# A change to a kernel

A Trainium2 kernel in raw Bass. Each change is traced through the code before it is run; then its result is given, and at the end why.

## The inputs

From the reference program:

~~~python
D_MODEL = 1024
BATCH = 1
SEQ = 2048
DEPTH = 1
GRID_W = 64
CTX_LEN = 256
MIX_W = D_MODEL
HEAD_DIM = 64
GDN_W = MIX_W // 2
HGRN_W = MIX_W - GDN_W
GDN_HEADS = GDN_W // HEAD_DIM
HGRN_HEADS = HGRN_W // HEAD_DIM
CONV_W = 3
CHUNK = 64
D_FF = 4 * D_MODEL
N_MOD = 6
EPS = 1e-6
LB_FLOOR = 1e-30
IN_SIZES = (3 * GDN_W, GDN_W, 4 * GDN_HEADS, HGRN_W, HGRN_W, HGRN_W, HGRN_W, HGRN_W)
N_IN = 4 * GDN_W + 4 * GDN_HEADS + 5 * HGRN_W
kernel_name = 'hybrid_gdn_hgrn2_prefix_dit'
_drawn_inputs = setup_inputs
def setup_inputs(seed: int = 0) -> dict:
    key = jax.random.key(seed)
    ks = jax.random.split(key, 20)
    nrm = lambda k, shape, s: jax.random.normal(k, shape, jnp.float32) * s
    x = nrm(ks[0], (BATCH, SEQ, D_MODEL), 1.0)
    c = nrm(ks[1], (BATCH, D_MODEL), 1.0)
    ctx = nrm(ks[2], (BATCH, CTX_LEN, D_MODEL), 1.0)
    c_ctx = nrm(ks[3], (D_MODEL,), 1.0)
    w_mod = nrm(ks[4], (DEPTH, D_MODEL, N_MOD * D_MODEL), D_MODEL ** -0.5)
    b_mod = nrm(ks[5], (DEPTH, N_MOD * D_MODEL), 0.02)
    norm1_g = 1.0 + nrm(ks[6], (DEPTH, D_MODEL), 0.05)
    norm2_g = 1.0 + nrm(ks[7], (DEPTH, D_MODEL), 0.05)
    w_in = nrm(ks[8], (DEPTH, D_MODEL, N_IN), D_MODEL ** -0.5)
    conv_w = nrm(ks[9], (DEPTH, CONV_W, 3 * GDN_W), CONV_W ** -0.5)
    a_log = jnp.log(jax.random.uniform(ks[10], (DEPTH, 2, GDN_HEADS), jnp.float32, 1.0, 16.0))
    dt_bias = jnp.log(jnp.expm1(jax.random.uniform(ks[11], (DEPTH, 2, GDN_HEADS), jnp.float32, 1e-3, 1e-1)))
    gdn_norm_g = 1.0 + nrm(ks[12], (DEPTH, HEAD_DIM), 0.05)
    hgrn_norm_g = 1.0 + nrm(ks[13], (DEPTH, HEAD_DIM), 0.05)
    lb_logits = nrm(ks[14], (DEPTH, 2, HGRN_W), 0.5)
    w_out = nrm(ks[15], (DEPTH, MIX_W, D_MODEL), MIX_W ** -0.5)
    w_mlp1 = nrm(ks[16], (DEPTH, D_MODEL, D_FF), D_MODEL ** -0.5)
    w_mlp2 = nrm(ks[17], (DEPTH, D_FF, D_MODEL), D_FF ** -0.5)
    final_g = 1.0 + nrm(ks[18], (D_MODEL,), 0.05)
    return {'x': x, 'c': c, 'ctx': ctx, 'c_ctx': c_ctx, 'w_mod': w_mod, 'b_mod': b_mod,
            'norm1_g': norm1_g, 'norm2_g': norm2_g, 'w_in': w_in, 'conv_w': conv_w,
            'a_log': a_log, 'dt_bias': dt_bias, 'gdn_norm_g': gdn_norm_g, 'hgrn_norm_g': hgrn_norm_g,
            'lb_logits': lb_logits, 'w_out': w_out, 'w_mlp1': w_mlp1, 'w_mlp2': w_mlp2, 'final_g': final_g}
def setup_inputs(seed=0):
    import zlib
    import numpy as np
    out = dict(_drawn_inputs(seed))
    spreads = {}
    factors = {'ctx': 6.992, 'c_ctx': 5.646, 'gdn_norm_g': 3.738, 'hgrn_norm_g': 4.815}
    for name, (base, spread) in spreads.items():
        noise = np.random.default_rng([zlib.crc32(name.encode()), seed]).standard_normal(out[name].shape)
        drawn = base * np.exp(spread * noise) if base else spread * noise
        out[name] = __import__('jax').numpy.asarray(drawn.astype(out[name].dtype))
    for name, factor in factors.items():
        out[name] = (out[name] * factor).astype(out[name].dtype)
    return out
~~~

## The kernel

This version passes the check below. Parts that the changes do not touch are left out, as marked.

~~~python
from contextlib import ExitStack
import numpy as np
import concourse.bass as bass
from concourse import mybir
from concourse.alu_op_type import AluOpType as ALU
F32 = mybir.dt.float32
F32R = mybir.dt.float32r
I32 = mybir.dt.int32
ACT = mybir.ActivationFunctionType
AX_X = mybir.AxisListType.X
ds = bass.ds
P = 128
# ... lines 13 to 17 left out
HEADS = 8
# ... lines 19 to 21 left out
CH = 64
# ... lines 23 to 29 left out
TB = 512
# ... lines 31 to 35 left out
K_INCL, K_EYE, K_L1T, K_LV, K_SEL, K_LAST = 3, 4, 5, 6, 16, 18
K_PAIR = 20
# ... lines 38 to 75 left out
def phase_front(nc, e):
# ... lines 77 to 80 left out
    with nc.cleanup_on_exit(), ExitStack() as ctx:
        def sb(n, s, dt=F32):
            return ctx.enter_context(nc.sbuf_tensor(n, s, dt))
        def sem(n):
            return nc.alloc_semaphore(name="n_" + n)
# ... lines 86 to 94 left out
        pt = ctx.enter_context(nc.psum_tensor("n_pt", [P, 3, 512], F32))
# ... lines 96 to 112 left out
        turned, copied, u_ready, hi_ready, lo_ready = sem("turned"), sem("copied"), sem("u"), sem("hi"), sem("lo")
# ... lines 114 to 119 left out
        with nc.Block() as block:
# ... lines 121 to 159 left out
            def _(pe):
# ... lines 161 to 166 left out
                def turn(b, k):
                    g = 8 * b + k
                    if g >= 3:
                        pe.wait_ge(copied, g - 2)
                    for a in range(BLOCKS[b][0]):
                        if k == 0:
                            tile_in(pe, b, a)
                        last = nc.tensor.transpose(pt[:, g % 3, a * P:(a + 1) * P],
                                                   x_tile(b, a)[:, k // 4, k % 4 * P:(k % 4 + 1) * P], e.ident)
                    last.then_inc(turned, 1)
# ... lines 177 to 273 left out
            def _(dve):
# ... lines 275 to 303 left out
                def inverse(b):
                    t, n = T0[b], BLOCKS[b][0]
                    dve.wait_ge(root, b + 1)
                    dve.reciprocal(rs[:, t:t + n], rs[:, t:t + n]).then_inc(inv, 1)
                    dve.wait_ge(inv, b + 1)
                    if b:
                        dve.wait_ge(bc_ready, b)
                    for a in range(n):
                        last = dve.tensor_scalar(diag[:, a, :], e.ident, rs[:, t + a:t + a + 1], None, ALU.mult)
                    last.then_inc(diag_ready, 1)
# ... lines 314 to 365 left out
def phase_project(nc, e):
    with ExitStack() as ctx:
        def sb(n, s, dt=F32):
            return ctx.enter_context(nc.sbuf_tensor(n, s, dt))
        def sem(n):
            return ctx.enter_context(nc.semaphore(n))
# ... lines 372 to 403 left out
        AL = TB + CTX // 4
# ... lines 405 to 443 left out
        with nc.Block() as block:
# ... lines 445 to 584 left out
            def _(act):
                def split(q, n_in, groups, m=P):
# ... lines 587 to 589 left out
                    nc.scalar.activation(whi[:, q, :, 0:m], raw[:, q, :, 0:m], ACT.Copy).then_inc(w_hi, 1)
                act.wait_ge(w_in[0], 16)
                nc.scalar.activation(whi[:, 0].rearrange("p k (q r) -> p k q r", q=4),
                                     raw[:, 0, :, 0:AB_W].unsqueeze(2).to_broadcast([P, KT, 4, AB_W]), ACT.Copy).then_inc(w_hi, 1)
                split(1, 16, None)
                for j, (bank, _, _, _, lat) in enumerate(FULL):
                    act.wait_ge(group_full, j + 1)
                    for q in (range(4) if lat is None else (lat,)):
                        r = slice(32 * q, 32 * q + 32)
                        src = pg[r, bank, CH * q:CH * (q + 1)] if lat is None else pg[r, bank, :]
                        to = slice(TB, AL) if lat is None else slice(0, TB)
# ... lines 601 to 611 left out
                def begin(m, j):
# ... lines 613 to 619 left out
                    nc.scalar.activation(yrow[m % 2][:, at:at + w], pg[:, bank, 0:w], ACT.Copy, scale=tap(m, 1)).then_inc(begun, 1)
# ... lines 621 to 664 left out
                def one_kind(kind, col, has, b):
                    bl = blocks_of(has)
                    n = len(bl)
                    with act.Fori(0, TILES // 2) as i:
                        for u in range(2):
# ... lines 670 to 674 left out
                            for j, (bank, w, at, _, lat) in enumerate(bl):
# ... lines 676 to 692 left out
                                f = {"ga": ACT.Silu, "hq": ACT.Silu, "hv": ACT.Copy}.get(kind, ACT.Sigmoid)
# ... lines 694 to 703 left out
            def _(dve):
# ... lines 705 to 709 left out
                dve.tensor_tensor(wlo[:, 0].rearrange("p k (q r) -> p k q r", q=4),
                                  raw[:, 0, :, 0:AB_W].unsqueeze(2).to_broadcast([P, KT, 4, AB_W]),
# ... lines 712 to 724 left out
                dve.memset(m[:, 0:AL:CH], 0.0).then_inc(ab_d, 1)
# ... lines 726 to 728 left out
                dve.memset(m[:, 0:AL:CH], 1.0).then_inc(ab_d, 1)
                dve.memset(m[:, CH - 1:AL:CH], 0.0).then_inc(ab_d, 1)
# ... lines 731 to 800 left out
def at(i, n0, per, c):
    return n0 * per + c if i is None else i * per + (n0 * per + c)
def context_rows(eng, e, n):
    src = {"f": e.shf, "k": e.shk, "v": e.shv}[n]
    eng.dma_start(e.c_rows[n], src[:, :, 0:CTX].rearrange("h p t -> p h t")).then_inc(e.c_in[n], 16)
def context_scans(dve, e, first, end):
    f, sc = e.c_rows["f"], e.c_s
    one = e.ones[0:HD, 0:C2 - 1], e.ones[HD:P, 0:C2 - 1]
    for j in range(first, end):
# ... lines 810 to 812 left out
        last = dve.tensor_tensor_scan(sc[HD:P, h, a + 1:b], f[HD:P, h, a:b - 1], one[1], 1.0, ALU.mult, ALU.mult)
    last.then_inc(e.c_scanned, end - first)
def context_decays(dve, e):
# ... lines 816 to 819 left out
    for c in range(NC2):
        for lo, edge in ((0, c * C2), (HD, (c + 1) * C2 - 1)):
            last = dve.tensor_tensor(e.gtot[lo:lo + HD, c, :], sc[lo:lo + HD, :, edge], f[lo:lo + HD, :, edge], ALU.mult)
# ... lines 823 to 831 left out
        for n, src in (("f", e.shf), ("k", e.shk)):
# ... lines 833 to 835 left out
def phase_gdn(nc, e):
    with nc.cleanup_on_exit(), ExitStack() as ctx:
        def sb(n, s, dt=F32):
            return ctx.enter_context(nc.sbuf_tensor(n, s, dt))
        def sem(n):
            return nc.alloc_semaphore(name=n)
        W = [2, PAIRS, CH]
        msk = sb("g_msk", [P, K_PAIR + 1 - K_INCL, P])
# ... lines 844 to 846 left out
        kqa, kvb, qb = sb("g_kqa", [P, 2, 2, PAIRS, CH]), sb("g_kvb", [P, 2, 2, PAIRS, CH]), sb("g_qb", [P, *W])
        grow = sb("g_grow", [P, *W])
        cola, colb, glb = sb("g_cola", [P, 3, 2, PAIRS]), sb("g_colb", [P, 3, 2, PAIRS]), sb("g_glb", [P, 2, PAIRS])
        dd, ee, ei, c1, c1e, c2 = (sb("g_" + n, [P, *W]) for n in ("dd", "ee", "ei", "c1", "c1e", "c2"))
        nn, nn2, tt, tt2, amb = (sb("g_" + n, [P, *W]) for n in ("nn", "nn2", "tt", "tt2", "amb"))
        am = [sb(f"g_am{p}", [P, *W]) for p in range(2)]
        txs, txs2 = sb("g_txs", [P, 2, *W]), sb("g_txs2", [P, 2, *W])
        kd, z, vn, o1, o, s, s1 = (sb("g_" + n, [P, *W]) for n in ("kd", "z", "vn", "o1", "o", "s", "s1"))
        carry = sb("g_carry", [1, 8])
        pa, pc, pb, pd = (ctx.enter_context(nc.psum_tensor("g_p" + n, [P, 2, *W], F32)) for n in "acbd")
        const_in, rows_in, turned, prep, prep_a = (sem("g_" + n) for n in ("const", "rows_in", "turned", "prep", "prep_a"))
        kqa_in, kvb_in, qb_in, grow_in, o_out, go = (sem("g_" + n) for n in ("kqa_in", "kvb_in", "qb_in", "grow_in", "oout", "go"))
# ... lines 859 to 864 stand in the diff
        nn2_ready, tt2_ready, amb_ready = sem("g_nn2"), sem("g_tt2"), sem("g_amb")
        z_half, z_ready, o1_ready, o_ready, s_ready = sem("g_zh"), sem("g_z"), sem("g_o1"), sem("g_o"), sem("g_s")
# ... lines 867 to 869 left out
        def slot(k):
            return msk[:, k - K_INCL, :]
        def wide(k):
# ... lines 873 to 880 stand in the diff
            return slice(h * HD, (h + 1) * HD)
        def sources_first(t):
            return t.rearrange("p g (k b) t -> p k g b t", k=2)
        def steps(eng, first, body):
            first()
# ... lines 886 to 890 left out
        def steps_by_two(eng, first, body):
            first()
# ... lines 893 to 904 left out
        with nc.Block() as block:
            @block.sync
            def _(sp):
                prime(sp, o_out)
                def load_rows(i, n):
                    for g in range(2):
                        v = e.sgam[g][ds(chunks(i, n)[g], 1)].rearrange("c (a h) t -> h c a t", h=2)
                        for h in range(2):
                            sp.dma_start(grow[h * HD:(h + 1) * HD, g:g + 1],
                                         v[h].unsqueeze(0).to_broadcast([HD, 1, PAIRS, CH])).then_inc(grow_in, 16)
# ... lines 915 to 932 left out
                def first():
# ... lines 934 to 961 left out
                first()
# ... lines 963 to 975 left out
            def _(pe):
                def to_tokens(out, l, r, straight=True):
                    for g in range(2):
                        for w in range(2):
                            for b in range(2):
                                for h in range(2):
                                    y = w if straight else w ^ h
                                    last = nc.tensor.matmul(out(halves(h), b, 2 * g + y), l(halves(b), g, 2 * w + h),
                                                            r(halves(b), g, 2 * w + h), start=True, stop=True)
                    return last
                def to_channels(out, l, r):
                    for g in range(2):
                        for w in range(2):
                            for b in range(2):
                                for h in range(2):
                                    last = nc.tensor.matmul(out(halves(b), h, 2 * g + w), l(halves(h), g, 2 * w + b),
                                                            r(halves(h), g, 2 * w + b), start=True, stop=True)
                    return last
                def turn(out, x, swap=0):
                    for g in range(2):
                        for w in range(2):
                            for b in range(2):
                                for y in range(2):
                                    last = nc.tensor.matmul(out(halves(y ^ swap & w), b, 2 * g + w), x(halves(b), g, 2 * w + y),
                                                            e.ident[halves(b), halves(b)], start=True, stop=True)
                    return last
                def across(out, l, r):
                    for g in range(2):
                        for b in range(2):
                            for w in range(2):
                                for h in range(2):
                                    last = nc.tensor.matmul(out(halves(h ^ w), h, 2 * g + b), l(halves(h), g, 2 * w + b),
                                                            r(halves(h), g, 2 * w + b), start=True, stop=True)
                    return last
# ... lines 1010 to 1018 left out
                def keyed(out, l, r):
# ... lines 1020 to 1024 left out
                                    last = nc.tensor.matmul(out(halves(b), x, 2 * g + w), l(halves(x), g, 2 * w + b),
                                                            r(halves(x), h, 2 * g + b), start=True, stop=True)
# ... lines 1027 to 1038 stand in the diff
                    for _ in range(n):
                        nc.tensor.matmul(pd[:, 0].rearrange("p w a t -> p (w a t)")[:, 0:3 * P], e.ident, e.cst[:, :, :],
                                         start=True, stop=True)
                def first():
                    warm(4)
                    pe.wait_ge(rows_in, 16 * 8)
                    for j in range(8):
                        last = nc.tensor.transpose(
                            (pa, pc)[j // 4][:, 0].rearrange("p w a t -> p (w a t)")[:, 72 * (j % 4):72 * (j % 4) + 72],
                            rows[:, j, :], e.ident[0:72, 0:72])
                    last.then_inc(turned, 1)
# ... lines 1050 to 1052 left out
                    tot = pa[:, 1].rearrange("p w a t -> p (w a t)")
                    for d in range(2):
                        nc.tensor.matmul(tot[:, 144 * d:144 * d + 144], slot(K_SEL + d), colq[:, Q_GAM, :, d, :], start=True, stop=True)
                    nc.tensor.matmul(pc[:, 1].rearrange("p w a t -> p (w a t)")[:, 0:288], slot(K_PAIR),
                                     colq[:, Q_BETA], start=True, stop=True)
                    for d in range(2):
                        for h in range(2):
                            n = 2 * d + h
                            for b in range(2):
                                last = nc.tensor.matmul(
                                    pb[halves(b), 0].rearrange("p w a t -> p (w a t)")[:, 72 * n:72 * n + 72],
                                    slot(K_LAST + d)[:, halves(h)], colq[:, Q_GAM, :, d, b::2], start=True, stop=True)
                    last.then_inc(turned, 1)
# ... lines 1066 to 1070 left out
                def gram(i, n):
                    pe.wait_ge(kqa_in, at(i, n, 32, 32))
                    if i is not None or n:
                        pe.wait_ge(tx_ready, at(i, n, 3, 0))
                        pe.wait_ge(tx_rest, at(i, n, 3, 0))
                    pe.sem_inc(go, 1)
                    to_tokens(side(pa, 0), chan(kqa, 0), chan(kqa, 0))
                    to_tokens(side(pa, 1), chan(kqa, 0), chan(kqa, 1)).then_inc(kkq_done, 1)
                def body(i, n, a, c, pre):
                    m = n - 1
                    def product(l):
                        if l == 0:
                            pe.wait_ge(tt_init, at(i, n, 1, 1))
                            pe.wait_ge(am_ready, at(i, n, 1, 1))
# ... lines 1085 to 1114 stand in the diff
                        turn(side(pd, 0), chan(kvb, 0), 1)
                        turn(side(pb, 1), chan(kvb, 1)).then_inc(kv_turned, 1)
                    def ks():
# ... lines 1118 to 1120 left out
                        to_tokens(side(pb, 0), chan(kvb, 0), of_state).then_inc(ks_done, 1)
                    def qs():
                        pe.wait_ge(z_ready, at(i, m, 1, 1))
                        pe.wait_ge(qb_in, at(i, m, 32, 32))
                        pe.sem_inc(go, 1)
                        to_tokens(side(pd, 0), tile(qb), of_state, False).then_inc(qs_done, 1)
# ... lines 1127 to 1133 stand in the diff
                        keyed(side(pd, 1), tile(kd), tile(vn)).then_inc(kdvn_done, 1)
                    def amvn():
# ... lines 1136 to 1138 left out
                        back(side(pb, 0), tile(amb), tile(vn)).then_inc(amvn_done, 1)
# ... lines 1140 to 1178 left out
                first()
# ... lines 1180 to 1184 left out
            def _(act):
# ... lines 1186 to 1194 left out
                def first():
                    act.dma_start(msk[:, :, :], e.consts[:, K_INCL:K_PAIR + 1, :]).then_inc(const_in, 16)
                    for g in range(2):
# ... lines 1198 to 1203 stand in the diff
                            n = 2 * d + h
                            at_w = slice(2 * d + 1, 2 * d + 5, 3) if h else slice(2 * d, 2 * d + 6, 5)
                            src = pb[:, 0].rearrange("p w a t -> p (w a t)")[:, 72 * n:72 * n + 72].rearrange("p (c w) -> p c w", w=2)
# ... lines 1207 to 1218 left out
                    last.then_inc(prep_a, 1)
                def body(i, n, a, c, pre):
# ... lines 1221 to 1230 stand in the diff
                            act.wait_ge(amvn_done, at(i, n, 1, 0))
                        src = am[n % 2]
                        nc.scalar.activation(amb[:, :, 0:2, :], src[:, :, 0:2, :], ACT.Copy)
                        nc.scalar.activation(amb[halves(1), :, 2:4, :], src[halves(0), :, 2:4, :], ACT.Copy)
                        nc.scalar.activation(amb[halves(0), :, 2:4, :], src[halves(1), :, 2:4, :], ACT.Copy).then_inc(amb_ready, 1)
                    def hand_nn():
                        act.wait_ge(nn_ready, at(i, n, 1, 1))
                        if c:
                            act.wait_ge(tx2_done, at(i, m, 2, 2))
                        nc.scalar.activation(nn2[:, :, :, :], nn[:, :, :, :], ACT.Copy).then_inc(nn2_ready, 1)
                    def hand_tt():
                        act.wait_ge(pred_done, at(i, n, 2, 2))
                        if c:
                            act.wait_ge(tz_done, at(i, m, 1, 1))
                        nc.scalar.activation(tt2[:, :, :, :], tt[:, :, :, :], ACT.Copy).then_inc(tt2_ready, 1)
# ... lines 1246 to 1262 left out
                steps_by_two(act, first, body)
            @block.gpsimd
            def _(pool):
# ... lines 1266 to 1273 left out
                def seeds(i, n):
                    nc.gpsimd.tensor_tensor(c2[:, :, :, :], wide(K_EYE), col(cola[:, Q_BETA]), ALU.mult).then_inc(c_ready, 1)
                    nc.gpsimd.tensor_tensor(c1[:, :, :, :], wide(K_L1T), col(cola[:, Q_CN]), ALU.mult).then_inc(c_half, 1)
                def masked(i, n):
                    pool.wait_ge(c_half, at(i, n, 1, 1))
                    pool.wait_ge(exp_ready, at(i, n, 1, 1))
                    nc.gpsimd.tensor_tensor(c1e[:, :, :, :], c1[:, :, :, :], ee[:, :, :, :], ALU.mult).then_inc(c1e_ready, 1)
                    if i is not None or n:
                        pool.wait_ge(am_ready, at(i, n, 1, 0))
                    nc.gpsimd.tensor_tensor(ei[:, :, :, :], ee[:, :, :, :], wide(K_INCL), ALU.mult).then_inc(ei_ready, 1)
                def take_colb(i, n):
                    st = i + n if i is not None else n
                    nc.gpsimd.tensor_copy(colb[:, :, :, :].unsqueeze(2), colq[:, Q_KDEC:Q_REST, ds(st, 1)])
                    nc.gpsimd.tensor_copy(glb[:, :, :].rearrange("p g (o s) -> p o (g s)", o=1),
# ... lines 1288 to 1293 stand in the diff
                    seeds(None, 0)
                    masked(None, 0)
                    pool.wait_ge(prep_a, 2)
                def body(i, n, a, c, pre):
                    m = n - 1
                    if pre:
                        gaps(i, n + 1)
# ... lines 1301 to 1307 stand in the diff
                    if c:
                        pool.wait_ge(s_ready, at(i, m, 1, 1))
# ... lines 1310 to 1318 left out
                steps(pool, first, body)
            @block.vector
            def _(dve):
                prime(dve, o_ready)
                at = by_two
                def decay(i, n):
                    dve.wait_ge(exp_ready, at(i, n, 1, 1))
                    dve.wait_ge(kkq_done, at(i, n, 1, 1))
# ... lines 1327 to 1333 stand in the diff
                def attend(i, n):
                    dve.wait_ge(ei_ready, at(i, n, 1, 1))
                    if i is not None or n > 1:
# ... lines 1337 to 1342 stand in the diff
                        for d in range(2):
                            src = v[:, 144 * d:144 * d + 144].rearrange("p (c a) -> p c a", a=PAIRS)
# ... lines 1345 to 1347 left out
                    dve.wait_ge(turned, 2)
                    dve.wait_ge(prep, 4)
                    tot = pa[:, 1].rearrange("p w a t -> p (w a t)")
# ... lines 1351 to 1353 left out
                    mate = pc[:, 1].rearrange("p w a t -> p (w a t)")[:, 0:288].rearrange("p (c d a) -> p c d a", d=2, a=PAIRS)
# ... lines 1355 to 1359 left out
                    dve.wait_ge(e.c_in["f"], 16)
                    context_scans(dve, e, 0, 5)
# ... lines 1362 to 1377 stand in the diff
                    def handed_block():
# ... lines 1379 to 1385 stand in the diff
                        if c:
                            dve.wait_ge(kdvn_done, at(i, m, 1, 1))
                        dve.tensor_tensor(heads_first(kd), pd[:, :, 0], heads_first(col(colb[:, Q_KDEC - 3])), ALU.mult).then_inc(kd_ready, 1)
                    def residual():
                        dve.wait_ge(colb_ready, at(i, m, 1, 1))
                        dve.wait_ge(ks_done, at(i, m, 1, 1))
                        dve.tensor_tensor(heads_first(z), pb[:, :, 0], heads_first(col(colb[:, Q_EG - 3])), ALU.mult).then_inc(z_half, 1)
                    def residual_end():
                        dve.wait_ge(z_half, at(i, m, 1, 1))
                        dve.wait_ge(kv_turned, at(i, m, 1, 1))
                        dve.tensor_tensor(heads_first(z), heads_first(z), pb[:, :, 1], ALU.subtract).then_inc(z_ready, 1)
                    def carried():
                        dve.wait_ge(qs_done, at(i, m, 1, 1))
                        dve.tensor_tensor(heads_first(o1), pd[:, :, 0], heads_first(col(colb[:, Q_EGO - 3])), ALU.mult).then_inc(o1_ready, 1)
# ... lines 1400 to 1405 left out
                    def output():
# ... lines 1407 to 1411 left out
                        dve.tensor_tensor(sources_first(o), sources_first(o1), pb[:, :, 0].rearrange("p k (g b) t -> p k g b t", g=2), ALU.add).then_inc(o_ready, 1)
# ... lines 1413 to 1453 left out
                steps_by_two(dve, first, body)
def phase_hgrn_context(nc, e):
    with ExitStack() as ctx:
        def sb(n, s, dt=F32):
            return ctx.enter_context(nc.sbuf_tensor(n, s, dt))
        def sem(n):
            return ctx.enter_context(nc.semaphore(n))
# ... lines 1461 to 1463 left out
        turned, copied, summed, taken = sem("c_turned"), sem("c_copied"), sem("c_summed"), sem("c_taken")
        vturned, vcopied = sem("c_vturned"), sem("c_vcopied")
        with nc.Block() as block:
            @block.vector
            def _(dve):
                dve.wait_ge(turned, 2)
                dve.tensor_copy(kt[:, 8:16, :].rearrange("p (b a) t -> p b (a t)", b=2), ps[:, 2:4, :]).then_inc(copied, 1)
                for j in range(4):
# ... lines 1472 to 1475 left out
                    last.then_inc(taken, 1)
            @block.tensor
            def _(pe):
# ... lines 1479 to 1484 left out
                for j in range(NC2 * HEADS):
                    last = nc.tensor.transpose(ps[:, j // 4, (j % 4) * P:(j % 4 + 1) * P],
                                               k[:, j % HEADS, (j // HEADS) * C2:(j // HEADS + 1) * C2], e.ident)
                    if j % 8 == 7:
                        last.then_inc(turned, 1)
# ... lines 1490 to 1500 left out
            def _(act):
                act.wait_ge(vturned, 1)
                nc.scalar.activation(vt[:, :, :].rearrange("p (b a) t -> p b (a t)", b=2), ps[:, 4:6, :], ACT.Copy).then_inc(vcopied, 1)
                act.wait_ge(turned, 1)
                nc.scalar.activation(kt[:, 0:8, :].rearrange("p (b a) t -> p b (a t)", b=2), ps[:, 0:2, :], ACT.Copy).then_inc(copied, 1)
def phase_hgrn_chunks(nc, e):
    with nc.cleanup_on_exit(), ExitStack() as ctx:
        def sb(n, s, dt=F32):
            return ctx.enter_context(nc.sbuf_tensor(n, s, dt))
        def sem(n):
            return nc.alloc_semaphore(name=n)
        def lanes(n, s):
            return [sb(f"b_{n}{g}", s) for g in range(2)]
        def turns(n, s, first=None):
            return [[first[g] if first and p == 0 else sb(f"b_{n}{g}{p}", s) for p in range(2)] for g in range(2)]
        def sems(n):
            return [sem(f"b_{n}{g}") for g in range(2)]
        W = [HEADS, C2]
        NP = NL2 // 2
        NA = L2 - 1
        msk = sb("b_msk", [P, NA, HD])
        fb, ks, qb = (turns(n, [P, *W], e.b_rows[r]) for n, r in (("f", "f"), ("ks", "k"), ("q", "q")))
        qp, km = (turns(n, [P, *W]) for n in ("qp", "km"))
        am, ax = (turns(n, [P, HEADS, HD]) for n in ("am", "ax"))
        vb, vt = turns("v", [P, PAIRS, C2], e.b_rows["v"]), turns("vt", [P, PAIRS, C2])
        gg, qdr, kdt = lanes("gg", [P, *W]), lanes("qdr", [P, *W]), sb("b_kdt", [P, HEADS, 2, HD])
        carry = sb("b_carry", [1, 4 * L2])
        pf, pb = (ctx.enter_context(nc.psum_tensor(f"b_p{n}", [P, 2, HEADS, HD], F32)) for n in "fb")
        px = ctx.enter_context(nc.psum_tensor("b_px", [P, 2, HEADS, HD], F32))
        py = ctx.enter_context(nc.psum_tensor("b_py", [P, PAIRS, C2], F32))
# ... lines 1531 to 1540 left out
        def at(i, j, per, c):
            return j * per + c if i is None else i * (2 * per) + (j * per + c)
# ... lines 1543 to 1546 left out
        def blocks(g, p, l):
            if l == 0:
                return fb[g][p][:, :, :]
            n = C2 >> l
            off = sum(C2 >> k for k in range(1, l))
            return gg[g][:, :, off:off + n]
# ... lines 1553 to 1578 left out
        with nc.Block() as block:
            @block.sync
            def _(sp):
# ... lines 1582 to 1641 left out
                def first():
                    for x in range(2):
                        r = slice(x * HD, x * HD + HD)
                        sp.dma_start(msk[r], e.consts[r, K_PAIR:K_PAIR + NA, r]).then_inc(const_in, 16)
                def second():
# ... lines 1647 to 1709 left out
            def _(pe):
# ... lines 1711 to 1745 left out
                def across(g, i, m):
                    p = m % 2
                    pe.wait_ge(q_up[g], at(i, m, L2, NA))
                    pe.wait_ge(km_up[g], at(i, m, L2, NA))
                    pe.wait_ge(k_up[g], at(i, m, L2, NA))
                    pe.wait_ge(a_up[g], at(i, m, NA, NA))
                    pe.sem_inc(go, 1)
                    for h in range(HEADS):
                        nc.tensor.matmul(pf[lo, g, h, :], ks[g][p][lo, h, lo], qp[g][p][lo, h, hi], start=True, stop=True)
                        last = nc.tensor.matmul(pf[hi, g, h, :], km[g][p][hi, h, hi], qp[g][p][hi, h, ::-1][:, lo], start=True, stop=True)
                    last.then_inc(level_done[g], 1)
# ... lines 1757 to 1766 left out
                def sums(g, i, m):
# ... lines 1768 to 1789 left out
                    new = py[:, :, :].rearrange("p a (y d) -> p (a y) d", y=2)
# ... lines 1791 to 1803 left out
                def first():
# ... lines 1805 to 1825 left out
            def _(act):
                lo, hi = slice(0, HD), slice(HD, P)
                def keys(g, i, m):
                    act.wait_ge(k_in[g][m % 2], got(i, m, 32))
                    nc.scalar.activation(km[g][m % 2][lo], ks[g][m % 2][lo], ACT.Copy)
                    nc.scalar.activation(km[g][m % 2][hi], ks[g][m % 2][hi, :, ::-1], ACT.Copy).then_inc(km_first[g], 1)
                def head(g, i, m):
                    p = m % 2
                    act.wait_ge(v_turned[g], at(i, m, 1, 1))
                    nc.scalar.activation(vt[g][p][:, :, :], py[:, :, :], ACT.Copy).then_inc(vt_ready[g], 1)
                    act.wait_ge(seed[g], at(i, m, 1, 1))
                    nc.scalar.activation(am[g][p][:, :, :], px[:, 0, :, :], ACT.Copy).then_inc(a_seed[g], 1)
                def level(g, i, m, l):
                    p = m % 2
                    act.wait_ge(k_up[g], at(i, m, L2, l + 1))
                    nc.scalar.activation(half(km[g][p][hi], l, 1), half(ks[g][p][hi, :, ::-1], l, 1), ACT.Copy).then_inc(km_up[g], 1)
                    if l == L2 - 1:
                        act.wait_ge(level_done[g], at(i, m, L2, L2))
                        nc.scalar.activation(ax[g][p][:, :, :], pf[:, g], ACT.Copy).then_inc(a_last[g], 1)
                def tail(g, i, m):
# ... lines 1846 to 1851 left out
                    nc.scalar.activation(qdr[g][hi], qp[g][p][hi, :, ::-1], ACT.Copy).then_inc(qdr_ready[g], 1)
# ... lines 1853 to 1857 left out
                    nc.scalar.activation(kdt[:, :, :, :].rearrange("p h x d -> p x h d"), px[:, :, :, :], ACT.Copy).then_inc(kt_ready[g], 1)
                    act.wait_ge(qdr_ready[g], at(i, m, 1, 1))
                    act.dma_start(e.sqd[HD:P, :, ds(tok, C2)], qdr[g][hi]).then_inc(stored[g], 16)
                def outputs(g, i, m):
                    act.wait_ge(o_full[g], at(i, m, 1, 1))
                    out = (2 * m + g) * C2 if i is None else i * (4 * C2) + (2 * m + g) * C2
                    nc.scalar.activation(e.oi[:, :, ds(out, C2)].rearrange("p a (x t) -> p x a t", x=2),
                                         px[:, :, 0:PAIRS, :], ACT.Copy).then_inc(o_taken[g], 1)
                def first():
# ... lines 1867 to 1886 left out
            def _(pool):
# ... lines 1888 to 1919 left out
                def total(g, i, m):
                    n = 2 * m + g + NC2 if i is None else i * 4 + (2 * m + g + NC2)
                    pool.wait_ge(g_up[g], at(i, m, NA, NA))
                    nc.gpsimd.tensor_copy(e.gtot[:, ds(n, 1), :].rearrange("p o h -> p (o h)"),
                                          blocks(g, m % 2, L2).rearrange("p h o -> p (h o)")).then_inc(gt_done[g], 1)
                def first():
# ... lines 1926 to 1942 left out
            def _(dve):
                def attend(g, i, m, l):
# ... lines 1945 to 1950 left out
                    for which, y in ((1, pf[:, g]), (0, pb[:, g])):
                        where = msk[:, l, :].bitcast(I32).rearrange("p (b w s) -> p b w s", w=2, s=1 << l)[:, :, which, :]
# ... lines 1953 to 1993 left out
                def first():
# ... lines 1995 to 2007 left out
def phase_hgrn_states(nc, e):
    NS = NC2 + NL2
    with ExitStack() as ctx:
        def sb(n, s, dt=F32):
            return ctx.enter_context(nc.sbuf_tensor("s_" + n, s, dt))
        def sem(n):
            return ctx.enter_context(nc.semaphore("s_" + n))
# ... lines 2015 to 2023 left out
        G, at = TB // CH, nc.sbuf_base
# ... lines 2025 to 2034 left out
        with nc.Block() as block:
# ... lines 2036 to 2155 left out
            def _(dve):
# ... lines 2157 to 2170 left out
                def inverse(a):
                    dve.wait_ge(root, a + 1)
                    dve.reciprocal(rt[:, a % 2, :], rt[:, a % 2, :]).then_inc(inv, 1)
# ... lines 2174 to 2200 left out
def phase_recurrences(nc, e):
    with ExitStack() as ctx:
        e.delta = ctx.enter_context(nc.sbuf_tensor("h_delta", [P, NC2 + NL2, HEADS, HD], F32))
        e.gtot = ctx.enter_context(nc.sbuf_tensor("h_gtot", [P, NC2 + NL2, HEADS], F32))
        e.oi = ctx.enter_context(nc.sbuf_tensor("h_oi", [P, PAIRS, SEQ], F32))
        part = [e.oi[:, a, :] for a in range(PAIRS)]
# ... lines 2207 to 2255 left out
def phase_merge(nc, e):
    G = TB // CH
    with ExitStack() as ctx:
        def sb(n, s, dt=F32):
            return ctx.enter_context(nc.sbuf_tensor(n, s, dt))
        def sem(n):
            return ctx.enter_context(nc.semaphore(n))
# ... lines 2263 to 2270 left out
        pt = ctx.enter_context(nc.psum_tensor("y_pt", [P, 2, PAIRS, TB], F32))
# ... lines 2272 to 2276 left out
        added, squared, summed, root, inv, scaled, turned, gated = (
# ... lines 2278 to 2436 left out
def phase_out(nc, e):
    FC = FF // D
    with ExitStack() as ctx:
        def sb(n, s, dt=F32):
            return ctx.enter_context(nc.sbuf_tensor("o_" + n, s, dt))
        def sem(n):
            return ctx.enter_context(nc.semaphore("o_" + n))
# ... lines 2444 to 2447 left out
        part = sb("part", [P, 3, TB])
# ... lines 2449 to 2452 left out
        bank = ctx.enter_context(nc.psum_tensor("o_pg", [P, 4, TB], F32))
        pt = ctx.enter_context(nc.psum_tensor("o_pt", [P, 4, TB], F32))
# ... lines 2455 to 2464 left out
        turned, h_taken, h_joined, h_out = sem("turned"), sem("h_taken"), sem("h_joined"), sem("h_out")
# ... lines 2466 to 2473 left out
        LAST_OF = {at - 1: k for k, at in enumerate(SETS) if k}
# ... lines 2475 to 2518 left out
        with nc.Block() as block:
            @block.sync
            def _(sp):
# ... lines 2522 to 2603 left out
                for i in range(N + 2):
                    last, first = i in LAST_OF, i - 1 in LAST_OF
# ... lines 2606 to 2698 left out
            def _(pe):
# ... lines 2700 to 2730 left out
                def turn(i):
                    pe.wait_ge(scaled, 2 * (i + 1))
                    if i:
                        pe.wait_ge(h_taken, 8 * i)
                    for k in range(KT):
                        for m in range(2):
                            to, tile = pt[:, k // 2, (k % 2 * 2 + m) * P:(k % 2 * 2 + m + 1) * P], x_tile(i)[:, m, k * P:(k + 1) * P]
                            if i < M1 - 2:
                                last = nc.tensor.transpose(to, tile, e.ident)
                            else:
                                last = nc.tensor.matmul(to, tile, diag[:, m, :], start=True, stop=True)
                    last.then_inc(turned, 1)
# ... lines 2743 to 2869 left out
            def _(dve):
# ... lines 2871 to 2914 left out
                def inverse(i):
                    n = i if i < M1 else NW + i - (N - NW)
                    dve.wait_ge(root, n + 1)
                    dve.reciprocal(rs[:, :], rs[:, :]).then_inc(inv, 1)
# ... lines 2919 to 2958 left out
def program(nc, a):
# ... lines 2960 to 2965 left out
    with ExitStack() as ctx:
        def dram(n, s):
            return nc.dram_tensor("scr_" + n, s, F32, kind="Internal").ap()
        def sb(n, s, dt=F32):
            return ctx.enter_context(nc.sbuf_tensor(n, s, dt))
# ... lines 2971 to 3017 left out
~~~

## The check

Each version is built for the chip and then run in the instruction-level simulator with its race detector on. The run must end, and the outputs must be finite and agree with the reference within bounds. A version can fail by a data race, a semaphore race, a deadlock, NaN or inf, wrong values, a read of memory that it has not written, or a refusal by the build. The simulator fills memory that was never written with NaN and refuses most reads of bytes that still belong to an earlier tile.

## Change 1, to the kernel above

~~~diff
--- before.py
+++ after.py
@@ -859,6 +859,7 @@
         kkq_done, kv_turned, ks_done, qs_done = sem("g_kkq"), sem("g_kv"), sem("g_ks"), sem("g_qs")
         tz_done, kdvn_done, amvn_done = sem("g_tz"), sem("g_kdvn"), sem("g_amvn")
         tx_done, pa_done, pred_done = sem("g_tx"), sem("g_pa"), sem("g_pred")
+        tx_turned, tx2_turned, tx_clear = sem("g_txt"), sem("g_tx2t"), sem("g_txc")
         tx2_done, pa2_done, pred2_done = sem("g_tx2"), sem("g_pa2"), sem("g_pred2")
         tx_ready, tx2_ready, tx_rest = sem("g_txr"), sem("g_txr2"), sem("g_txrest")
         nn_ready, tt_half, tt_init, am_ready, kd_ready = sem("g_nn"), sem("g_tth"), sem("g_tti"), sem("g_am"), sem("g_kd")
@@ -873,8 +874,23 @@
             return slot(k).rearrange("p (g t) -> p g t", g=2).unsqueeze(2).to_broadcast([P, *W])
         def heads_first(t):
             return t.rearrange("p g (w y) t -> p y (g w) t", y=2)
-        def blocks(k):
-            return msk[:, k - K_INCL:k - K_INCL + 2, :].rearrange("p (o k) (w t) -> p o (k w) t", o=1, t=CH).to_broadcast([P, *W])
+        def edge(l):
+            return 2 << l
+        def banks(t):
+            return t[:, :, :, :, :].rearrange("p y k a t -> p y (k a t)")
+        def taken(t, l, turned):
+            n = edge(l)
+            v = t[:, :, :, :, :].rearrange("p y k a t -> p (y k a t)").rearrange("p (y x q) -> p y x q", x=2, q=P)
+            return v[:, :, int(turned)].rearrange("p y (b x s) -> p y b x s", x=2, s=n)[:, :, :, 1, :]
+        def replace(eng, t, src, l):
+            n = edge(l)
+            for g in range(2):
+                to = t[:, :, 2 * g:2 * g + 2, :].rearrange("p y w t -> p y (w t)")
+                new = banks(src)[:, :, (2 * P + n) * g:(2 * P + n) * g + P]
+                where = msk[:, K_LV + 2 * l + g - K_INCL:K_LV + 2 * l + g - K_INCL + 1, :].to_broadcast([P, 2, P]).bitcast(I32)
+                to, new, where = (v.rearrange("p y (b x s) -> p y b x s", x=2, s=n)[:, :, :, 1 - g, :] for v in (to, new, where))
+                last = eng.copy_predicated(to, where, new)
+            return last
         def col(t):
             return t.unsqueeze(3).to_broadcast([P, *W])
         def halves(h):
@@ -1027,12 +1043,23 @@
                     return last
                 def tile(t):
                     return lambda r, g, a: t[r, g, a, :]
+                def inverse(t):
+                    return lambda r, g, a: t[r, a % 2, 2 * g + a // 2, :]
+                def part(t, first, second):
+                    def view(r, y, a):
+                        at = (first, second)[a // 2] + a % 2 * CH
+                        return banks(t)[r, y, at:at + CH]
+                    return view
+                def straight(t, l):
+                    return part(t, 0, 2 * P + edge(l))
+                def turned_at(t, l):
+                    return part(t, P + edge(l), 3 * P)
                 def side(t, w):
                     return lambda r, g, a: t[r, g, w, a, :]
                 def chan(t, j):
                     return lambda r, g, a: t[r, g, j, a, :]
-                def by_head(t, k):
-                    return lambda r, g, a: t[r, a % 2, k, 2 * g + a // 2, :]
+                def by_head(v):
+                    return lambda r, g, a: v(r, a % 2, 2 * g + a // 2)
                 def of_state(r, g, a):
                     return s[r, a % 2 ^ a // 2, 2 * g + a // 2, :]
                 def warm(n):
@@ -1085,30 +1112,30 @@
                         else:
                             pe.wait_ge(pred_done, at(i, n, 2, l))
                         pe.sem_inc(go, 1)
-                        turn(side(pa, 1), tile(tt))
-                        to_channels(side(pa, 0), tile(nn), tile(tt)).then_inc(tx_done, 1)
+                        turn(turned_at(pa, l), inverse(tt)).then_inc(tx_turned, 1)
+                        to_channels(straight(pa, l), tile(nn), inverse(tt)).then_inc(tx_done, 1)
                     def grown(l):
                         pe.wait_ge(tx_ready, at(i, n, 3, l + 1))
                         pe.wait_ge(tx_rest, at(i, n, 3, l + 1))
                         pe.sem_inc(go, 1)
-                        to_tokens(side(pa, 0), by_head(txs, 1), by_head(txs, 0)).then_inc(pa_done, 1)
+                        to_tokens(straight(pa, l), by_head(turned_at(txs, l)), by_head(straight(txs, l))).then_inc(pa_done, 1)
                     def late_product(l):
                         pe.wait_ge(pred2_done, at(i, m, 3, l - 2))
                         pe.wait_ge(nn2_ready, at(i, m, 1, 1))
                         pe.sem_inc(go, 1)
-                        turn(side(pc, 1), tile(tt2))
-                        to_channels(side(pc, 0), tile(nn2), tile(tt2)).then_inc(tx2_done, 1)
+                        turn(turned_at(pc, l), inverse(tt2)).then_inc(tx2_turned, 1)
+                        to_channels(straight(pc, l), tile(nn2), inverse(tt2)).then_inc(tx2_done, 1)
                     def late_grown(l):
                         pe.wait_ge(tx2_ready, at(i, m, 2, l - 2))
                         pe.sem_inc(go, 1)
-                        to_tokens(side(pc, 0), by_head(txs2, 1), by_head(txs2, 0)).then_inc(pa2_done, 1)
+                        to_tokens(straight(pc, l), by_head(turned_at(txs2, l)), by_head(straight(txs2, l))).then_inc(pa2_done, 1)
                     def handed_grown():
                         pe.wait_ge(tx_ready, at(i, n, 3, 3))
                         pe.wait_ge(tx_rest, at(i, n, 3, 3))
                         if c:
                             pe.wait_ge(pred2_done, at(i, m, 3, 3))
                         pe.sem_inc(go, 1)
-                        to_tokens(side(pc, 0), by_head(txs, 1), by_head(txs, 0)).then_inc(pa2_done, 1)
+                        to_tokens(straight(pc, 2), by_head(turned_at(txs, 2)), by_head(straight(txs, 2))).then_inc(pa2_done, 1)
                     def kv():
                         pe.wait_ge(kvb_in, at(i, n, 32, 32))
                         pe.sem_inc(go, 1)
@@ -1127,7 +1154,7 @@
                     def tz():
                         pe.wait_ge(pred2_done, at(i, m, 3, 3))
                         pe.sem_inc(go, 1)
-                        across(side(pb, 1), tile(tt2), tile(z)).then_inc(tz_done, 1)
+                        across(side(pb, 1), inverse(tt2), tile(z)).then_inc(tz_done, 1)
                     def kdvn():
                         pe.wait_ge(o1_ready, at(i, m, 1, 1))
                         pe.sem_inc(go, 1)
@@ -1198,6 +1225,7 @@
                         act.dma_start(kqa[:, g].rearrange("p (c j) a t -> p c (j a t)", c=1),
                                       e.skqv[:, ds(chunks(None, 0)[g], 1), 0:2 * PAIRS].rearrange("p c j t -> p c (j t)")
                                       ).then_inc(kqa_in, 16)
+                    act.wait_ge(tx_clear, 1)
                     act.wait_ge(prep, 5)
                     for d in range(2):
                         for h in range(2):
@@ -1221,10 +1249,12 @@
                     m = n - 1
                     def take(l):
                         act.wait_ge(tx_done, at(i, n, 3, l + 1))
-                        nc.scalar.activation(txs[:, 0], pa[:, 0], ACT.Copy).then_inc(tx_ready, 1)
+                        nc.scalar.activation(taken(txs, l, False), taken(pa, l, False), ACT.Copy).then_inc(tx_ready, 1)
                     def late_take(l):
+                        act.wait_ge(tx2_turned, at(i, m, 2, l - 2))
+                        nc.scalar.activation(taken(txs2, l, True), taken(pc, l, True), ACT.Copy)
                         act.wait_ge(tx2_done, at(i, m, 2, l - 2))
-                        nc.scalar.activation(txs2[:, :, :, :, :], pc[:, :, :, :, :], ACT.Copy).then_inc(tx2_ready, 1)
+                        nc.scalar.activation(taken(txs2, l, False), taken(pc, l, False), ACT.Copy).then_inc(tx2_ready, 1)
                     def keep_am():
                         act.wait_ge(am_ready, at(i, n, 1, 1))
                         if c:
@@ -1288,6 +1318,8 @@
                                           glq[:, ds(st, 1)]).then_inc(colb_ready, 1)
                 def first():
                     nc.gpsimd.memset(s[:, :, :, :], 0.0).then_inc(s_ready, 1)
+                    nc.gpsimd.memset(txs[:, :, :, :, :], 0.0)
+                    nc.gpsimd.memset(txs2[:, :, :, :, :], 0.0).then_inc(tx_clear, 1)
                     pool.wait_ge(prep, 5)
                     pool.wait_ge(const_in, 16)
                     gaps(None, 0)
@@ -1301,7 +1333,7 @@
                     if a:
                         pool.wait_ge(tt_half, at(i, n, 1, 1))
                         pool.wait_ge(c_ready, at(i, n, 1, 1))
-                        nc.gpsimd.tensor_tensor(tt[:, :, :, :], tt[:, :, :, :], c2[:, :, :, :], ALU.add).then_inc(tt_init, 1)
+                        nc.gpsimd.tensor_tensor(tt[:, :, :, :], tt[:, :, :, :], heads_first(c2), ALU.add).then_inc(tt_init, 1)
                     if pre:
                         pool.wait_ge(tt_init, at(i, n, 1, 1))
                         seeds(i, n + 1)
@@ -1327,7 +1359,7 @@
                     dve.wait_ge(c1e_ready, at(i, n, 1, 1))
                     if i is not None or n:
                         dve.wait_ge(tt2_ready, at(i, n, 1, 0))
-                    dve.tensor_tensor(heads_first(tt), pa[:, :, 0], heads_first(c1e), ALU.mult).then_inc(tt_half, 1)
+                    dve.tensor_tensor(tt[:, :, :, :], pa[:, :, 0], heads_first(c1e), ALU.mult).then_inc(tt_half, 1)
                     if i is not None or n:
                         dve.wait_ge(nn2_ready, at(i, n, 1, 0))
                     dve.tensor_tensor(heads_first(nn), pa[:, :, 0], heads_first(ee), ALU.mult).then_inc(nn_ready, 1)
@@ -1337,6 +1369,7 @@
                         dve.wait_ge(amb_ready, at(i, n, 1, -1))
                     dve.tensor_tensor(heads_first(am[n % 2]), pa[:, :, 1], heads_first(ei), ALU.mult).then_inc(am_ready, 1)
                 def first():
+                    dve.wait_ge(tx_clear, 1)
                     dve.wait_ge(turned, 1)
                     for y, k in ((pa, Q_GAM), (pc, Q_BETA)):
                         v = y[:, 0].rearrange("p w a t -> p (w a t)")
@@ -1362,16 +1395,16 @@
                 def body(i, n, a, c, pre):
                     m = n - 1
                     def take_rest(i, n, l):
-                        dve.wait_ge(tx_done, at(i, n, 3, l + 1))
-                        dve.tensor_copy(txs[:, 1], pa[:, 1]).then_inc(tx_rest, 1)
+                        dve.wait_ge(tx_turned, at(i, n, 3, l + 1))
+                        dve.tensor_copy(taken(txs, l, True), taken(pa, l, True)).then_inc(tx_rest, 1)
                     def grow_block(l):
                         dve.wait_ge(pa_done, at(i, n, 2, l + 1))
                         dve.memset(carry[:, l:l + 1], 0.0)
-                        dve.copy_predicated(heads_first(tt), blocks(K_LV + 2 * l).bitcast(I32), pa[:, :, 0]).then_inc(pred_done, 1)
+                        replace(dve, tt, pa, l).then_inc(pred_done, 1)
                     def late_block(l):
                         dve.wait_ge(pa2_done, at(i, m, 3, l - 1))
                         dve.memset(carry[:, l:l + 1], 0.0)
-                        dve.copy_predicated(heads_first(tt2), blocks(K_LV + 2 * l).bitcast(I32), pc[:, :, 0]).then_inc(pred2_done, 1)
+                        replace(dve, tt2, pc, l).then_inc(pred2_done, 1)
                     def solved():
                         dve.wait_ge(tz_done, at(i, m, 1, 1))
                         dve.tensor_copy(vn[:, :, :, :], pb[:, :, 1]).then_inc(vn_ready, 1)
@@ -1379,7 +1412,7 @@
                         dve.wait_ge(pa2_done, at(i, n, 3, 1))
                         dve.wait_ge(tt2_ready, at(i, n, 1, 1))
                         dve.memset(carry[:, 2:3], 0.0)
-                        dve.copy_predicated(heads_first(tt2), blocks(K_LV + 4).bitcast(I32), pc[:, :, 0]).then_inc(pred2_done, 1)
+                        replace(dve, tt2, pc, 2).then_inc(pred2_done, 1)
                     def keys():
                         dve.wait_ge(kv_turned, at(i, n, 1, 1))
                         dve.wait_ge(colb_ready, at(i, n, 1, 1))
~~~

### Trace

1. Hunks in order.
- 859: three semaphores, `tx_turned`, `tx2_turned`, `tx_clear`.
- 873: `blocks` gives way to `edge`, `banks`, `taken`, `replace`.
- 1027: views `inverse`, `part`, `straight`, `turned_at`; `by_head` takes a view.
- 1085: `product`, `late_product` and the grown steps use the new columns of `pa`, `pc`, `txs`, `txs2`; the transpose has its own increment.
- 1127: `tz` reads `tt2` through `inverse`.
- 1198, 1337: ACT and DVE wait on `tx_clear`.
- 1221: `take` and `late_take` copy partial columns.
- 1288: GpSimd clears `txs` and `txs2`.
- 1301, 1327: `tt` is stored heads-first.
- 1362, 1379: `take_rest` waits on `tx_turned`; `replace` does the predicated copies.

2. Geometry. `pa` is `[P, 2, *W]` with `W = [2, PAIRS, CH]`. The head slices (`a % 2`, `2 * g + a // 2`) and `side` give PAIRS = 4, CH = 64. One first index is 2·4·64 = 512 fp32 = 2 KiB, so index 0 is one bank and index 1 the next. Four such tensors take all eight banks, as before.

3. Do straight and turned columns collide as bytes? Within a bank, `straight` is 0..128 and 256+n..384+n; `turned_at` is 128+n..256+n and 384..512, with n = 2, 4, 8, 16, 32. They overlap at 384..384+n. `taken` cuts the bank into 128-column pieces and keeps positions whose bit n is set, so 384..384+n is not kept. The product overwrites only columns that nobody wants. Columns 256..256+n, the tail of the first turned part, are also unkept. Closed.

4. Do the kept columns match `replace`? For direction 0, straight starts at 0, so kept means odd blocks; `1 - g` = 1 picks odd blocks. For direction 1, straight starts at 256+n, so a kept odd position is a logical even block; `1 - g` = 0 picks even blocks, and `new` begins at `(2 * P + n) * g` = 256+n. These agree. The turned parts keep the opposite parity, as an off-diagonal block needs. Unkept columns of `txs` feed only unkept columns or unmasked rows of the output, because the contraction runs over partitions.

5. Layout of `tt`. Old storage was `[g, a]`; heads-first is y = a % 2, (g w) = 2g + a // 2. `inverse` reads `t[r, a % 2, 2 * g + a // 2, :]`. DVE writes `tt` from `pa[:, :, 0]` with `heads_first(c1e)`, GpSimd adds `heads_first(c2)`, and `hand_tt` copies all of it unchanged. `replace` takes `2 * g:2 * g + 2`, whose two 64-column rows are contiguous. Closed by the matching index.

6. Operands. `taken` is `[P, 4, b, n]`, at most three free dimensions; `copy_predicated` has `[P, 2, b, n]` three times, with one PSUM input. The mask index is 6 + 2l + g, up to 15 for l = 4, below `K_SEL = 16`. GpSimd touches only SBUF: `c2`, `tt`, `txs`, `txs2`. No refusal appears.

7. Is `txs` written before PE reads it? GpSimd clears both and increments `tx_clear` on the second memset. Each Q7 core takes its share of the first memset before the second, so completion of the second covers both. DVE and ACT each wait for 1 before any take; PE reads after `tx_ready` and `tx_rest`. No NaN arises from the unkept columns.

8. Counts. `product` runs for l = 0, 1, 2 and raises `tx_turned` three times a chunk; `take_rest` waits `at(i, n, 3, l + 1)`: 1, 2, 3, then 4 for chunk 1. `late_product` runs for l = 3, 4; `late_take` waits `at(i, m, 2, l - 2)`: 1, 2. Both match their producers. No missing increment or deadlock appears from these lines. The order of the steps in the left-out part of `body` is set aside here; a deadlock could still lie in it.

9. Does an early take overwrite `txs` that an earlier grown still reads? `tx_turned` of a later product fires on a matmul behind that grown on PE. By the Trainium skill's TensorE page, matmuls start and complete in program order, so the grown is finished. `txs2` closes the same way.

10. What may overlap the early take in PSUM? PE now issues:
`turn(turned_at(pa, l), inverse(tt)).then_inc(tx_turned, 1)`
`to_channels(straight(pa, l), tile(nn), inverse(tt)).then_inc(tx_done, 1)`
There is no wait between them. DVE does `dve.wait_ge(tx_turned, at(i, n, 3, l + 1))` and then reads `taken(pa, l, True)`. For chunk 0, l = 0, the value 1 releases DVE while PE starts its product matmuls. `to_channels` has loops g, w, b, h, two each: 16 matmuls, with `out(halves(b), h, 2 * g + w)`. The bank is h, so they alternate between both banks and both partition halves. The DVE copy reads all 128 partitions of both banks. The bytes are disjoint by step 3, but the banks and quadrants are the same.

11. Is that overlap harmless because the columns differ? The Trainium skill's page "PSUM — Partial Sum Buffer" says two engines in one bank and quadrant at once collide, even at disjoint columns, and that guarding must go by bank and quadrant. The old code put the wait on `tx_done`, after both matmul groups. The new wait removes that order. Nothing later restores it: `grown` waits for `tx_rest`, but the product's matmuls are already issued before it.

12. Is ACT separated from DVE? Before, `take` read `pa[:, 0]` and `take_rest` read `pa[:, 1]`: one bank each. Now both read both banks, since `taken` keeps all four (bank, k) pieces. ACT is released by `tx_done` and DVE by `tx_turned`; neither waits for the other, so a DVE read that begins late also meets the ACT read in the same bank. Waiting for the product to finish would not alone separate these two.

13. The late path repeats it. `late_take` waits `tx2_turned` and copies `taken(pc, l, True)` on ACT while PE writes `straight(pc, l)` in both banks of `pc`. `late_grown` waits on `tx2_ready`, which comes too late to protect the product.

14. Could DVE always be busy until the product ends? Its place in the queue stands in left-out lines, but no semaphore makes it so, and ACT's `late_take` has the same gap. If DVE is late, step 12 applies instead.

15. Weighing. Arithmetic, layouts, masks, clears and counts hold. The unordered same-bank accesses of `pa`, PE write against DVE read and DVE read against ACT read, come first, in the first chunk's first product; `pc` follows. The forecast is a data race of the PSUM bank conflict kind. The remaining doubt is whether these accesses meet in time or are judged by bytes only.

Verdict before the run: it fails with a data race (chance of passing: 23 in 100).

### Result

The version failed with a data race.

~~~text
PsumBankConflict: PSUM bank conflict (core 0): DVE READ(g_pa) and the earlier PE WRITE(g_pa) both use PSUM bank 0, partitions 0-31, and nothing orders them: the earlier instruction is PE instruction #4527 and engine DVE is only synchronized with PE instructions through #4514.
Prior Instruction I-7168 :  PE Matmult out=[dt.float32@g_pa_set+322:[[1024, 64], [1, 64]]] in=[dt.float32@g_tt_set+192:[[512, 64], [1, 64]], dt.float32@g_nn_set+384:[[512, 64], [1, 64]]] start_tensor_calc=True stop_tensor_calc=True tile_size=(64, 64) tile_position=(0, 0) 
Current Instruction I-8363 : DVE TensorCopy wait:S[g_txt]>=1 out=[dt.float32@g_txs_set+130:[[1024, 128], [256, 4], [4, 32], [1, 2]]] in=[dt.float32@g_pa_set+130:[[1024, 128], [256, 4], [4, 32], [1, 2]]]  update:S[g_txrest]++1
~~~

## Trying a fix

Steps 10 to 13 found it: DVE's `g_pa` read, released by `S[g_txt]>=1`, is ordered only through PE #4514, while the product write is #4527, in bank 0. `late_take` has the same fault. One repair is to await the product, in `late_take` too, and give ACT and DVE separate banks. It is DVE's `g_pa` read, released by `S[g_txt]>=1`, that is ordered only through PE #4514, while the product write is #4527, in bank 0.

~~~diff
--- before.py
+++ after.py
@@ -860,5 +860,5 @@
         tz_done, kdvn_done, amvn_done = sem("g_tz"), sem("g_kdvn"), sem("g_amvn")
         tx_done, pa_done, pred_done = sem("g_tx"), sem("g_pa"), sem("g_pred")
-        tx_turned, tx2_turned, tx_clear = sem("g_txt"), sem("g_tx2t"), sem("g_txc")
+        tx_clear = sem("g_txc")
         tx2_done, pa2_done, pred2_done = sem("g_tx2"), sem("g_pa2"), sem("g_pred2")
         tx_ready, tx2_ready, tx_rest = sem("g_txr"), sem("g_txr2"), sem("g_txrest")
@@ -879,8 +879,6 @@
         def banks(t):
             return t[:, :, :, :, :].rearrange("p y k a t -> p y (k a t)")
-        def taken(t, l, turned):
-            n = edge(l)
-            v = t[:, :, :, :, :].rearrange("p y k a t -> p (y k a t)").rearrange("p (y x q) -> p y x q", x=2, q=P)
-            return v[:, :, int(turned)].rearrange("p y (b x s) -> p y b x s", x=2, s=n)[:, :, :, 1, :]
+        def taken(t, l, first, end):
+            return banks(t)[:, first:end].rearrange("p y (b x s) -> p y b x s", x=2, s=edge(l))[:, :, :, 1, :]
         def replace(eng, t, src, l):
             n = edge(l)
@@ -1113,5 +1111,5 @@
                             pe.wait_ge(pred_done, at(i, n, 2, l))
                         pe.sem_inc(go, 1)
-                        turn(turned_at(pa, l), inverse(tt)).then_inc(tx_turned, 1)
+                        turn(turned_at(pa, l), inverse(tt))
                         to_channels(straight(pa, l), tile(nn), inverse(tt)).then_inc(tx_done, 1)
                     def grown(l):
@@ -1124,5 +1122,5 @@
                         pe.wait_ge(nn2_ready, at(i, m, 1, 1))
                         pe.sem_inc(go, 1)
-                        turn(turned_at(pc, l), inverse(tt2)).then_inc(tx2_turned, 1)
+                        turn(turned_at(pc, l), inverse(tt2))
                         to_channels(straight(pc, l), tile(nn2), inverse(tt2)).then_inc(tx2_done, 1)
                     def late_grown(l):
@@ -1250,10 +1248,8 @@
                     def take(l):
                         act.wait_ge(tx_done, at(i, n, 3, l + 1))
-                        nc.scalar.activation(taken(txs, l, False), taken(pa, l, False), ACT.Copy).then_inc(tx_ready, 1)
+                        nc.scalar.activation(taken(txs, l, 0, 1), taken(pa, l, 0, 1), ACT.Copy).then_inc(tx_ready, 1)
                     def late_take(l):
-                        act.wait_ge(tx2_turned, at(i, m, 2, l - 2))
-                        nc.scalar.activation(taken(txs2, l, True), taken(pc, l, True), ACT.Copy)
                         act.wait_ge(tx2_done, at(i, m, 2, l - 2))
-                        nc.scalar.activation(taken(txs2, l, False), taken(pc, l, False), ACT.Copy).then_inc(tx2_ready, 1)
+                        nc.scalar.activation(taken(txs2, l, 0, 2), taken(pc, l, 0, 2), ACT.Copy).then_inc(tx2_ready, 1)
                     def keep_am():
                         act.wait_ge(am_ready, at(i, n, 1, 1))
@@ -1396,6 +1392,6 @@
                     m = n - 1
                     def take_rest(i, n, l):
-                        dve.wait_ge(tx_turned, at(i, n, 3, l + 1))
-                        dve.tensor_copy(taken(txs, l, True), taken(pa, l, True)).then_inc(tx_rest, 1)
+                        dve.wait_ge(tx_done, at(i, n, 3, l + 1))
+                        dve.tensor_copy(taken(txs, l, 1, 2), taken(pa, l, 1, 2)).then_inc(tx_rest, 1)
                     def grow_block(l):
                         dve.wait_ge(pa_done, at(i, n, 2, l + 1))
~~~

Every take now follows the product's last matmul; ACT reads only bank 0 of `pa` and DVE only bank 1, so neither pair can meet. Both kinds of piece keep the same odd runs, so the bank view copies the same wanted columns. Counts stay at three and two a chunk. The risk left is a fault the early stop hid: the masks and shifted columns for the second direction, or an order in left-out lines. Chance of passing: 82 in 100.

The patched version passed the check.

The pass confirms that the patched lines are ordered and finite with matching outputs in the simulator; it was not run on a chip. The patch cures the fault: each take follows the product, and ACT and DVE read one bank of `pa` each. It gives up the change's early take beside the product, in `take_rest` and in `late_take`, and keeps the partial copies. No run tested the bank split or the `late_take` hunk alone. Separate banks are one way to keep ACT and DVE apart, not the only one: an order between their two reads would do it too.

## Why change 1 failed

The rule that decides is the one for PSUM: two engines must be kept apart by bank and quadrant, not by bytes. It comes from the Trainium skill's PSUM page, and the message applies it. Before the change `take_rest` waited for `tx_done`, after both matmul groups, and ACT and DVE each took a bank of their own.

A chip would be harmed if the accesses coincide: the PSUM page measures collisions at disjoint columns, with error 1004 and mostly wrong data for the reader.

The trace in hindsight. The forecast was right. Steps 10 and 11 decided it, and they hold.

The message settles the doubt of step 15: the check goes by bank and partitions, not by bytes, and asks for an order, not for a meeting in time. Steps 12 and 13 name further conflicts that no run shows; the patched version has neither. Step 8 set the unseen step order aside and counted `tx_turned` and `tx2_turned`, which the patched version no longer has; the pass shows only that the same wait values on `tx_done` and `tx2_done` do not deadlock.

To carry over. When a semaphore increment is moved to an earlier matmul group so that a reader may start sooner, check that the later group writes no PSUM bank and quadrant that the reader touches, even at disjoint columns, unless something else orders the two; check also two readers on different engines that now share a bank and quadrant with no order between them.
